# A change to a kernel

A Trainium2 kernel in Tile. Each change is traced through the code before it is run; then its result is given, and at the end why.

## The inputs

From the reference program:

~~~python
D_MODEL = 1024
BATCH = 1
SEQ = 512
DEPTH = 2
N_GROUPS = 4
GROUP_WIDTH = D_MODEL // N_GROUPS
D_MIX = N_GROUPS * GROUP_WIDTH
N_HEADS = 4
HEAD_DIM = GROUP_WIDTH // N_HEADS
CHUNK = 128
RET_CHUNK = 128
Q_BLOCK = 128
MLA_Q_LORA = D_MODEL // 4
MLA_KV_LORA = D_MODEL // 8
MLA_NOPE = HEAD_DIM
MLA_ROPE = HEAD_DIM // 2
MLA_V = HEAD_DIM
ROPE_BASE = 10000.0
D_FF = 4 * D_MODEL
EPS = 1e-6
IN_SPLIT_SIZES = (
    2 * GROUP_WIDTH,
    GROUP_WIDTH, GROUP_WIDTH, GROUP_WIDTH, GROUP_WIDTH,
    GROUP_WIDTH, GROUP_WIDTH, GROUP_WIDTH, N_HEADS,
    MLA_Q_LORA, MLA_KV_LORA, MLA_ROPE,
)
N_IN = sum(IN_SPLIT_SIZES)
IN_SPLIT_POINTS = tuple(np.cumsum(IN_SPLIT_SIZES)[:-1].tolist())
kernel_name = 'hymba_style_four_mixer_hybrid'
_drawn_inputs = setup_inputs
def setup_inputs(seed: int = 0) -> dict:
    key = jax.random.key(seed)
    ks = jax.random.split(key, 18)
    f32 = jnp.float32
    def nrm(k, shape, scale):
        return jax.random.normal(k, shape, f32) * scale
    def gain(k, shape):
        return 1.0 + 0.02 * jax.random.normal(k, shape, f32)
    return {
        'x': nrm(ks[0], (BATCH, SEQ, D_MODEL), 1.0),
        'g_mix_norm': gain(ks[1], (DEPTH, D_MODEL)),
        'w_in': nrm(ks[2], (DEPTH, D_MODEL, N_IN), D_MODEL ** -0.5),
        'b_forget': 2.0 + 0.1 * jax.random.normal(ks[3], (DEPTH, N_HEADS), f32),
        'g_sgu': gain(ks[4], (DEPTH, GROUP_WIDTH)),
        'w_spatial': nrm(ks[5], (DEPTH, N_HEADS, CHUNK, CHUNK), CHUNK ** -0.5),
        'b_spatial': gain(ks[6], (DEPTH, N_HEADS, CHUNK)),
        'g_mla_q': gain(ks[7], (DEPTH, MLA_Q_LORA)),
        'w_uq': nrm(ks[8], (DEPTH, MLA_Q_LORA, N_HEADS * (MLA_NOPE + MLA_ROPE)), MLA_Q_LORA ** -0.5),
        'g_mla_kv': gain(ks[9], (DEPTH, MLA_KV_LORA)),
        'w_ukv': nrm(ks[10], (DEPTH, MLA_KV_LORA, N_HEADS * (MLA_NOPE + MLA_V)), MLA_KV_LORA ** -0.5),
        'g_group_out': gain(ks[11], (DEPTH, D_MIX)),
        'w_out': nrm(ks[12], (DEPTH, D_MIX, D_MODEL), D_MIX ** -0.5),
        'g_ffn_norm': gain(ks[13], (DEPTH, D_MODEL)),
        'w_up': nrm(ks[14], (DEPTH, D_MODEL, D_FF), D_MODEL ** -0.5),
        'w_down': nrm(ks[15], (DEPTH, D_FF, D_MODEL), D_FF ** -0.5),
        'g_final': gain(ks[16], (D_MODEL,)),
    }
def setup_inputs(seed=0):
    import zlib
    import numpy as np
    out = dict(_drawn_inputs(seed))
    spreads = {}
    factors = {'g_sgu': 30.435,
     'b_spatial': 19.811,
     'g_mla_q': 6.762,
     'g_mla_kv': 3.573,
     'g_group_out': 2.971,
     'g_final': 8.085,
     'g_ffn_norm': 2.726}
    for name, (base, spread) in spreads.items():
        noise = np.random.default_rng([zlib.crc32(name.encode()), seed]).standard_normal(out[name].shape)
        drawn = base * np.exp(spread * noise) if base else spread * noise
        out[name] = __import__('jax').numpy.asarray(drawn.astype(out[name].dtype))
    for name, factor in factors.items():
        out[name] = (out[name] * factor).astype(out[name].dtype)
    return out
~~~

## The kernel

This version passes the check below. Parts that the changes do not touch are left out, as marked.

~~~python
from contextlib import ExitStack
import numpy as np
import concourse.bacc as bacc
import concourse.bass as bass
import concourse.tile as tile
from concourse import mybir
from concourse._compat import with_exitstack
from concourse.bass_utils import run_bass_kernel_spmd
F32 = mybir.dt.float32
F32R = mybir.dt.float32r
BF16 = mybir.dt.bfloat16
AF = mybir.ActivationFunctionType
ALU = mybir.AluOpType
AX = mybir.AxisListType
PSUM = bass.MemoryType.PSUM
P = 128
T = 512
NCH = T // P
DM = 1024
KD = DM // P
DEPTH = 2
NH = 4
HD = 64
GW = 256
DFF = 4096
EPS = 1e-6
NG2 = 420
ROPE_BASE = 10000.0
QBLK = 8
NU = 37
NW = 5
NBIG = 10
PV = {}
# ... lines 34 to 37 left out
NPV = _o
CC = {}
# ... lines 40 to 43 left out
NCC = _o
class _Tile:
    def __init__(self, od, pool, tag, bufs, shape, dtype, psum):
        self.pool, self.tag, self.bufs, self.shape, self.dtype, self.psum = pool, tag, bufs, shape, dtype, psum
        self.name = f"{tag}_{len(od.tiles)}"
        self.real = None
        self.left = 0
        self.seq = od.tag_n.setdefault(tag, [0, bufs, []])
        self.writes, self.reads = [], []
        self.held = False
        od.tiles.append(self)
    def view(self):
        n = int(np.prod(self.shape[1:]))
        return _View(self, (), 0, self.shape[0], np.arange(n, dtype=np.int32).reshape(self.shape[1:]), self.dtype)
    def get(self):
        if self.real is None:
            self.real = self.pool.tile(list(self.shape), self.dtype, tag=self.tag, bufs=self.bufs, name=self.name)
        return self.real
class _View:
    def __init__(self, tile, steps, p0, p1, idx, dtype):
        self.tile, self.steps, self.p0, self.p1, self.idx, self.dtype = tile, steps, p0, p1, idx, dtype
    @property
    def shape(self):
        return (self.p1 - self.p0,) + self.idx.shape
    def __getitem__(self, key):
        key = key if isinstance(key, tuple) else (key,)
        p0, p1, _ = key[0].indices(self.p1 - self.p0)
        idx = self.idx[key[1:]] if len(key) > 1 else self.idx
        return _View(self.tile, self.steps + (("i", key),), self.p0 + p0, self.p0 + p1, idx, self.dtype)
    def rearrange(self, pat, **kw):
        rhs = pat.split("->")[1].split()
        lhs = pat.split("->")[0].replace("(", " ( ").replace(")", " ) ").split()
        size, grp, d = dict(kw), None, 0
        for t in lhs[1:]:
            if t == "(":
                grp = []
            elif t == ")":
                n, miss = self.idx.shape[d], None
                for g in grp:
                    if g in size:
# ... lines 84 to 91 left out
            else:
                size[t] = self.idx.shape[d]
                d += 1
        out, grp = [], None
        for t in pat.split("->")[1].replace("(", " ( ").replace(")", " ) ").split()[1:]:
# ... lines 97 to 103 left out
            else:
                out.append(size[t])
        return _View(self.tile, self.steps + (("r", pat, kw),), self.p0, self.p1, self.idx.reshape(out), self.dtype)
    def bitcast(self, dt):
        return _View(self.tile, self.steps + (("c", dt),), self.p0, self.p1, self.idx, dt)
    def to_broadcast(self, shape):
        return _View(self.tile, self.steps + (("b", shape),), self.p0, self.p1, np.broadcast_to(self.idx, shape[1:]), self.dtype)
    def get(self):
        ap = self.tile.get()
        for s in self.steps:
            if s[0] == "i":
                ap = ap[s[1]]
            elif s[0] == "r":
                ap = ap.rearrange(s[1], **s[2])
            elif s[0] == "c":
                ap = ap.bitcast(s[1])
            else:
                ap = ap.to_broadcast(s[1])
        return ap
    def region(self):
        if self.tile.psum:
            return (0, P, 0, 1 << 20)
        return (self.p0, self.p1, int(self.idx.min()), int(self.idx.max()) + 1)
def _meets(a, b):
    return a[0] < b[1] and b[0] < a[1] and a[2] < b[3] and b[2] < a[3]
class _Op:
    __slots__ = ("eng", "call", "cost", "lat", "succ", "npred", "ready", "tiles", "prio", "no", "start", "unit", "alt", "table")
class _Order:
    LAT = {"pe": 200.0, "act": 150.0, "dve": 130.0, "pool": 160.0, "sp": 1900.0}
    def __init__(self, nc):
        self.eng = {"pe": nc.tensor, "act": nc.scalar, "dve": nc.vector, "pool": nc.gpsimd, "sp": nc.sync}
        self.tiles, self.tag_n, self.ops = [], {}, []
        self.prio = 0.0
        self.unit = None
    def proxy(self, name):
        od = self
        class E:
            def __getattr__(self, fn):
                return lambda *a, **k: od.record(name, fn, a, k)
        return E()
    def copy(self, out, src):
        self.either(("dve", "tensor_copy", (out, src), {}), ("act", "copy", (out, src), {}))
    def scale(self, out, src, s):
        self.either(("dve", "tensor_scalar", (out, src, s, None), {"op0": ALU.mult}), ("act", "activation", (out, src, AF.Copy), {"scale": s}))
    def either(self, a, b):
        self.record(*a)
        o = self.ops[-1]
        o.alt = {a[0]: (o.cost, o.call), b[0]: (self.cost(b[0], b[1], b[2][0], [b[2][1]], b[3]), self.caller(*b))}
    def caller(self, eng, fn, args, kw):
        e = self.eng[eng]
        def call():
            g = lambda a: a.get() if isinstance(a, _View) else a
            getattr(e, fn)(*[g(a) for a in args], **{n: g(a) for n, a in kw.items()})
        return call
    def cost(self, eng, fn, out, ins, k):
        n = int(np.prod(out.shape[1:])) if isinstance(out, _View) else 0
        ps = any(v.tile.psum for v in ins)
        if eng == "pe":
            if fn == "transpose":
                return 109.0
            a, b = [v for v in ins if not v.tile.psum][-2:]
            n = int(np.prod(b.shape[1:]))
            if a.dtype == F32:
                return 2.16 * n / 2.4 if a.shape[-1] == HD else max(4 * n / 2.4 + 4, 208.0)
            return max(n / 2.4 + 13.3, 110.0)
        ptr = any(v.shape[1:] == (1,) for v in ins[1:] + [x for x in (k.get("scale"), k.get("bias")) if isinstance(x, _View)])
        if fn == "tensor_tensor_scan":
            return 70.0 + 2.08 * n
        if eng == "dve":
            ni = max([n] + [int(np.prod(v.shape[1:])) for v in ins])
            fast = fn in ("tensor_copy", "tensor_scalar") and not ps and not out.tile.psum
            return 68.0 + (62.0 if ptr and fn != "tensor_tensor" else 0.0) + (0.52 if fast else 1.042) * ni
        if eng == "act":
            return (52.0 if ps else 94.0) + (93.0 if ptr else 0.0) + 0.833 * n + (93.0 if k.get("accum_out") is not None else 0.0)
        if fn == "memset":
            return 100.0 + 0.5 * n
        if k.get("op") == ALU.pow:
            return 300.0 + 165.0 * n
        return 133.0 + 2.13 * n
    def record(self, eng, fn, args, kw):
        outs, ins = [], list(kw.pop("beside", ()))
        for i, a in enumerate(args):
            if isinstance(a, _View):
                (outs if i == 0 else ins).append(a)
        for n, a in kw.items():
            if isinstance(a, _View):
                (outs if n == "accum_out" else ins).append(a)
        o = _Op()
        o.eng = "sp" if fn == "dma_start" else eng
        o.no = len(self.ops)
        o.prio, o.unit = self.prio, self.unit
        if fn == "dma_start":
            v = (outs + ins)[0]
            o.cost = max(400.0, v.shape[0] * np.prod(v.shape[1:]) * 4 / 350.0)
        else:
            o.cost = self.cost(eng, fn, outs[0], ins, kw)
        o.lat = self.LAT[o.eng]
        o.succ, o.npred, o.ready, o.start = [], 0, 0.0, None
        o.call = self.caller(eng, fn, args, kw)
        o.alt = None
        o.table = next((n for a, n in ((AF.Exp, "exp"), (AF.Tanh, "exp"), (AF.Ln, "ln")) if a in args), None) if eng == "act" else None
        deps = {}
        def dep(p):
            lat = p.lat
            if p.eng == o.eng == "pe":
                lat = 0.0
            elif o.eng in ("pool", "pe"):
                lat += 70.0
            deps[p.no] = max(deps.get(p.no, 0.0), lat)
        o.tiles = []
        for v, wr in [(x, False) for x in ins] + [(x, True) for x in outs]:
            t, r = v.tile, v.region()
            for p, q in t.writes:
                if p is not o and _meets(r, q):
                    dep(p)
            if wr:
                for p, q in t.reads:
                    if p is not o and _meets(r, q):
                        dep(p)
            if t not in o.tiles:
                o.tiles.append(t)
                t.left += 1
                if not t.writes:
                    t.no = len(t.seq[2])
                    t.seq[2].append(t)
            if wr:
                inside = lambda q: r[0] <= q[0] and q[1] <= r[1] and r[2] <= q[2] and q[3] <= r[3]
                t.writes = [x for x in t.writes if not inside(x[1])]
                t.reads = [x for x in t.reads if not inside(x[1])]
                t.writes.append((o, r))
            else:
                t.reads.append((o, r))
        for n, lat in deps.items():
            self.ops[n].succ.append((o, lat))
            o.npred += 1
        self.ops.append(o)
    def schedule(self):
        import heapq
        engs = ["pe", "act", "dve", "pool", "sp"]
        free = dict.fromkeys(engs, 0.0)
        cand = {e: [] for e in engs}
        live = dict.fromkeys(self.tag_n, 0)
        started = [-1]
        ev, order, tick = [], [], [0]
        def push(t, e):
            tick[0] += 1
            heapq.heappush(ev, (t, tick[0], e))
        def add(o):
            for e in o.alt or (o.eng,):
                cand[e].append(o)
                push(max(o.ready, free[e]), e)
        for o in self.ops:
            if o.npred == 0:
                add(o)
        waiting, table, first = {}, None, 1e9
        while ev:
            t, _, e = heapq.heappop(ev)
            if isinstance(e, _Tile):
                live[e.tag] -= 1
                for w in waiting.pop(e.tag, ()):
# ... lines 264 to 268 left out
            for o in cand[e]:
                if o.ready > t:
                    continue
                key = o.prio
                if o.unit is not None and e in ("act", "dve"):
                    key = o.no - (URGENT if o.unit <= started[0] + 2 else 0.0)
                if best is not None and key >= best[0]:
                    continue
                ok = True
                for x in o.tiles:
                    if x.held:
                        continue
                    used, bufs, allt = live[x.tag], x.bufs, x.seq
                    if used >= bufs:
                        ok = False
                        waiting.setdefault(x.tag, set()).add(e)
                        break
                    early = x.no - allt[0]
                    if early > AHEAD or early > 0 and bufs - used <= min(RESERVE.get(x.tag, 0), early):
                        ok = False
                        waiting.setdefault(x.tag, set()).add(e)
                        break
# ... lines 291 to 297 left out
            o = best[1]
            for x in o.alt or (e,):
                cand[x].remove(o)
            if o.alt:
                o.eng, (o.cost, o.call), o.lat = e, o.alt[e], self.LAT[e]
            o.start = t
            order.append(o)
            for x in o.tiles:
                if x.held:
                    continue
                live[x.tag] += 1
                x.held = True
                q = x.seq
                while q[0] < len(q[2]) and q[2][q[0]].held:
                    q[0] += 1
                for w in waiting.pop(x.tag, ()):
                    push(t, w)
            if e == "pe":
                first = min(first, t)
            if e == "pe" and o.unit is not None and o.unit > started[0]:
                started[0] = o.unit
                push(t, "act")
                push(t, "dve")
            end = t + o.cost * (2.0 if e == "pe" and t < first + PE_COLD else 1.0)
            if e == "act" and o.table and o.table != table:
                end += TABLE_LOAD if table else 0.0
                table = o.table
            free[e] = end
            push(end, e)
            for x in o.tiles:
                x.left -= 1
                if x.left == 0:
                    push(end + o.lat, x)
            for s, lat in o.succ:
                s.npred -= 1
                s.ready = max(s.ready, end + lat)
                if s.npred == 0:
                    add(s)
        assert len(order) == len(self.ops)
        self.total = max(free.values())
        return order
    def issue(self):
        for o in self.schedule():
            o.call()
URGENT = 1e9
TABLE_LOAD = 1300.0
PE_COLD = 4000.0
RESERVE = {"u": 16, "quad": 3, "big": 12}
AHEAD = 60
@with_exitstack
def hybrid_kernel(ctx: ExitStack, tc: tile.TileContext, xT_d, xt_d, par_d, sgu_d, gf_d, con_d, con2_d, wg2_d, win_d, wmla_d, wout_d, wup_d, wdn_d, out_d):
    nc = tc.nc
    od = _Order(nc)
    V, S, G, PE, Q = (od.proxy(n) for n in ("dve", "act", "pool", "pe", "sp"))
    const = ctx.enter_context(tc.tile_pool(name="const", bufs=1))
    wpool = ctx.enter_context(tc.tile_pool(name="wpool", bufs=1))
    up = ctx.enter_context(tc.tile_pool(name="up", bufs=1))
    sm = ctx.enter_context(tc.tile_pool(name="sm", bufs=1))
    psp = ctx.enter_context(tc.tile_pool(name="psp", bufs=1, space=PSUM))
    ctx.enter_context(tc.manual_schedule())
    def mk(pool, tag, bufs, shape, dt=F32, psum=False):
        return _Tile(od, pool, tag, bufs, shape, dt, psum).view()
    def cst(name, shape, dt=F32):
        return mk(const, name, 1, shape, dt)
    def psum(tag):
        return mk(psp, tag, {"acc": 2, "s": 3, "t": 2, "pv": 1}[tag], (P, T), psum=True)
    def u(dt=F32):
        return mk(up, "u", NU, (P, T), dt)
    def big():
        return mk(wpool, "big", NBIG, (P, 1024))
    def pair(dt=F32):
        t = big()
        t = t if dt == F32 else t.bitcast(dt)
        return t[:, 0:T], t[:, T:2 * T]
    def quad():
        return mk(up, "quad", 3, (P, 13 * P))
    def small(w=16, bufs=24):
        return mk(sm, f"sm{w}", bufs, (P, w))
    class prio:
        def __init__(self, ahead):
            self.ahead = ahead
        def __enter__(self):
            self.old = od.ahead
            od.ahead = self.ahead
        def __exit__(self, *a):
            od.ahead = self.old
    od.ahead = 0.0
    rec = od.record
    def record(*a):
        od.prio = len(od.ops) - od.ahead
        rec(*a)
    od.record = record
    def mm(out, a, b, start, stop, **kw):
        PE.matmul(out, a, b, start=start, stop=stop, **kw)
    def tr(out, a):
        PE.transpose(out, a, ident)
    def three(ps, ah, al, bh, bl, first, last, **kw):
        mm(ps, ah, bh, first, False, **kw)
        mm(ps, ah, bl, False, False, **kw)
        mm(ps, al, bh, False, last, **kw)
    chunk = lambda c: slice(c * P, (c + 1) * P)
    def split(dst_h, dst_l, src):
        S.copy(dst_h, src)
        V.tensor_tensor(dst_l, src, dst_h.bitcast(F32), op=ALU.subtract)
    nunit = [0]
    class Unit:
        def __init__(self, src, n=1024, nsplit=None, first=None, raw=None, by=None):
            k = nsplit or n
            self.no = nunit[0]
# ... lines 407 to 409 left out
            if raw is None:
                self.raw = load(src, n, first, by=by)
            self.h = mk(wpool, "wh", NW, (P, 1024), F32R)
            self.l = mk(wpool, "wl", NW, (P, 1024), F32R)
# ... lines 414 to 417 left out
            od.unit = None
    def load(src, n=1024, first=None, tile=None, by=None):
        raw = big() if tile is None else tile
        for c in ((0, n),) if first is None else ((0, first), (first, n)):
            (by or Q).dma_start(raw[:, c[0]:c[1]], src[:, c[0]:c[1]])
        return raw
    def weights(ref, n, size=1024):
        return [Unit(ref(i), size) for i in range(n)]
    class using:
        def __init__(self, unit):
            self.no = unit.no
        def __enter__(self):
            od.unit = self.no
        def __exit__(self, *a):
            od.unit = None
# ... lines 433 to 449 left out
    def C(n):
        o, w = CC[n]
        return con[:, o:o + w]
    def later(a, b):
        Q.dma_start(con[:, a:b], con_d[:, a:b])
    def PR(n, l):
        o, w = PV[n]
        return par[:, l * NPV + o:l * NPV + o + w]
# ... lines 458 to 468 left out
    for _ in range(WARM):
        mm(warm[:, 0:256], ones, state.rearrange("p a b -> p (a b)"), True, True)
    mwide = cst("mwide", (P, T))
    G.memset(mwide[:, 0:T - P], 0.0)
    def rsqrt(dst, src, scale, eps):
        n = src.shape[-1]
        ms = small()
        V.tensor_scalar(ms[:, :n], src, scale, eps, op0=ALU.mult, op1=ALU.add)
        G.tensor_tensor(dst, ms[:, :n], mhalf[:, :n], op=ALU.pow)
    def split_gain(src, g, to=None):
        h, lo = to or (u(F32R), u(F32R))
        S.activation(h, src, AF.Copy, scale=g)
        V.scalar_tensor_tensor(lo, src, g, h.bitcast(F32), op0=ALU.mult, op1=ALU.subtract)
        return h, lo
    def tok_rsqrt(acc, n, eps):
        ah, al = u(F32R), u(F32R)
        split(ah, al, acc)
        pt = psum("t")
        mm(pt, onesr, ah, True, False)
        mm(pt, onesr, al, False, True)
        ms, r = small(), small()
        for c in range(NCH):
            V.tensor_tensor_reduce(acc[:, chunk(c)], pt[:, chunk(c)], ident, 1.0 / n, eps, op0=ALU.mult, op1=ALU.add, accum_out=ms[:, c:c + 1])
        G.tensor_tensor(r[:, 0:NCH], ms[:, 0:NCH], mhalf[:, 0:NCH], op=ALU.pow)
        return r
    h4 = lambda t: t.rearrange("p (h d) -> p h d", h=NH)
    def bcast_tok(r):
        rh, rl = mk(sm, "smr", 4, (P, 4), F32R), small()
        V.tensor_copy(rh, r[:, 0:NCH])
        V.tensor_tensor(rl[:, 0:NCH], r[:, 0:NCH], rh.bitcast(F32), op=ALU.subtract)
        dh, dl = u(F32R), u(F32R)
        for d, x in ((dh, rh.bitcast(F32)), (dl, rl)):
            V.tensor_tensor(h4(d), ident[:, None, :].to_broadcast([P, NCH, P]), x[:, 0:NCH, None].to_broadcast([P, NCH, P]), op=ALU.mult)
        pb = psum("t")
        mm(pb, onesr, dh, True, False)
        mm(pb, onesr, dl, False, True)
        return pb
    h8 = lambda t: t.rearrange("p (h d) -> p h d", h=8)
    class Norm:
        def __init__(self, g):
            self.g = g
            self.h, self.l = [None] * KD, [None] * KD
            self.acc = None
        def feed(self, k):
            xk = xT(k)
            self.h[k], self.l[k] = split_gain(xk, self.g[:, k:k + 1])
            first = self.acc is None
            if first:
                self.acc = u()
            sq = self.acc if first else u()
            S.activation(sq, xk, AF.Square)
            if not first:
                (G if k < KD - 2 else V).tensor_tensor(self.acc, self.acc, sq, op=ALU.add)
        def finish(self):
            self.r = tok_rsqrt(self.acc, DM, EPS)
            self.rbc = u()
            V.tensor_copy(self.rbc, bcast_tok(self.r))
    x2 = lambda c, hf: xt[:, c, hf * T:(hf + 1) * T]
    class TokNorm:
        def __init__(self, g):
            self.g = g
            self.h, self.l = [None] * KD, [None] * KD
            self.ss = small(16)
        def feed(self, c, hf):
            S.activation(u(), x2(c, hf), AF.Square, scale=DM ** -0.5, accum_out=self.ss[:, 2 * c + hf:2 * c + hf + 1])
        def turn(self, hf):
            for k in range(4 * hf, 4 * hf + 4):
                tp = psum("t")
                for c in range(NCH):
                    tr(tp[:, chunk(c)], xt[:, c, k * P:(k + 1) * P])
                self.h[k], self.l[k] = split_gain(tp, self.g[:, k:k + 1])
        def mean(self):
            ms = small()
            V.scalar_tensor_tensor(ms[:, 0:NCH], self.ss[:, 0:8:2], EPS, self.ss[:, 1:8:2], op0=ALU.add, op1=ALU.add)
            return ms
        def square(self):
            self.r2 = small()
            V.reciprocal(self.r2[:, 0:NCH], self.mean()[:, 0:NCH])
        def finish(self):
            self.r = small()
            G.tensor_tensor(self.r[:, 0:NCH], self.mean()[:, 0:NCH], mhalf[:, 0:NCH], op=ALU.pow)
            self.rbc = u()
            V.tensor_copy(self.rbc, bcast_tok(self.r))
    def tok_group(us, ncols, nrm, evac, banks):
        kper = KD // len(us)
        step = len(banks)
        for c0 in range(0, NCH, step):
# ... lines 556 to 563 left out
            for i in range(step):
                evac(c0 + i, ps[i])
    def feat_tile(w, ks, evac, m, o0=0, bank="acc"):
        ps = psum(bank)
        nk = len(ks)
        for k in range(nk):
            o = o0 + k * P
            with using(w):
                three(ps, w.h[:, o:o + P], w.l[:, o:o + P], ks[k][0], ks[k][1], k == 0, k == nk - 1)
        evac(m, ps)
    def attention(terms, vtile, grp):
        ys = []
        for pr in range(2):
            pv = psum("pv")
            PTs = []
            for hh in range(2):
                h = 2 * pr + hh
                PT = quad()
# ... lines 582 to 609 left out
        V.tensor_tensor(s0, s0, s1, op=ALU.add)
# ... lines 611 to 618 left out
    def tok_to_feat(yt, grp):
        out = []
        for m in range(2):
            tp = psum("t")
            for c in range(NCH):
                tr(tp[:, chunk(c)], yt(c)[:, chunk(m)])
            out.append(split_gain(tp, grp[:, m:m + 1]))
        return out
    def std_heads(src, dst, eps):
        st = small(16)
        V.tensor_reduce(st[:, 0:4], h4(src), AX.X, ALU.add)
        V.tensor_scalar(st[:, 4:8], st[:, 0:4], -1.0 / HD, None, op0=ALU.mult)
        V.tensor_tensor(h4(dst), h4(src), st[:, 4:8, None].to_broadcast([P, NH, HD]), op=ALU.add)
        sq = u()
        S.activation(sq[:, 0:256], dst, AF.Square)
        V.tensor_reduce(st[:, 8:12], h4(sq[:, 0:256]), AX.X, ALU.add)
        rsqrt(st[:, 12:16], st[:, 8:12], 1.0 / HD, eps)
        V.tensor_tensor(h4(dst), h4(dst), st[:, 12:16, None].to_broadcast([P, NH, HD]), op=ALU.mult)
# ... lines 637 to 642 left out
    for l in range(DEPTH):
# ... lines 644 to 652 left out
        def evac_g2(c, ps):
            z = u()
            S.activation(z[:, :NG2], ps[:, :NG2], AF.Copy, scale=mix.r[:, c:c + 1])
            V.tensor_tensor(f[:, c * 4:c * 4 + 4], z[:, 0:4], PR("bf", l), op=ALU.add)
            sq = u()
            S.activation(sq[:, 0:256], z[:, 4:260], AF.Square, accum_out=ssq[:, c:c + 1])
            S.activation(sq[:, 256:384], z[:, 260:388], AF.Square, accum_out=ssq[:, 4 + c:5 + c])
            z2[c] = z
# ... lines 661 to 663 left out
        S.activation(e, ab, AF.Exp, scale=-1.0)
        S.activation(e, e, AF.Ln, bias=1.0)
        S.activation(small(16), e, AF.Exp)
        V.scalar_tensor_tensor(lf, f, 0.0, e, op0=ALU.min, op1=ALU.subtract)
# ... lines 668 to 718 left out
        for pr in range(2):
            ps = psum("s")
            o = pr * P
            three(ps, mkv.h[:, o:o + P], mkv.l[:, o:o + P], cT[2][0], cT[2][1], True, True)
            k0, k1 = u(), u()
            od.copy(k0[0:64], ps[0:64])
# ... lines 725 to 728 left out
        for c2 in range(2):
            v = u()
            ps = psum("s")
            for cc in range(2):
                cs = chunk(2 * c2 + cc)
                three(ps[:, cc * 256:(cc + 1) * 256], cT[2][0][:, cs], cT[2][1][:, cs], mkv.h[:, 256:512], mkv.l[:, 256:512], True, True)
            od.copy(v, ps)
            vD += [v[:, 0:256], v[:, 256:512]]
# ... lines 737 to 777 left out
        def evac_v(c, ps):
            S.activation(vCB[c], ps, AF.Copy, scale=mix.r[:, c:c + 1])
        tok_group(weights(lambda i: win_d[l, 8 + i], 4), 512, mix, evac_v, ["acc"])
        with prio(CAHEAD):
            yC = attention(lambda h: tC[h], lambda c: vCB[c], grp[:, 4:6])
# ... lines 783 to 789 left out
        def evac_b(c, ps):
            dr = small(8, 4)
            V.tensor_scalar(dr, C("dec")[:, c * 8:(c + 1) * 8], mix.r[:, c:c + 1], None, op0=ALU.mult)
            z, a, b = u(), qkB[c], u()
            V.tensor_tensor(h8(z), h8(ps), dr[:, :, None].to_broadcast([P, 8, HD]), op=ALU.mult)
            cs = slice(c * HD, (c + 1) * HD)
            V.tensor_tensor(h8(a), h8(z), C("cosb")[:, None, cs].to_broadcast([P, 8, HD]), op=ALU.mult)
            sb = C("sinb")[:, None, cs].to_broadcast([P, 8, HD])
            V.tensor_tensor(h8(b)[:, :, 0:32], h8(z)[:, :, 32:64], sb[:, :, 0:32], op=ALU.mult)
            V.tensor_tensor(h8(b)[:, :, 32:64], h8(z)[:, :, 0:32], sb[:, :, 32:64], op=ALU.mult)
            V.tensor_tensor(a, a, b, op=ALU.add)
        tok_group(weights(lambda i: win_d[l, 4 + i], 4), 512, mix, evac_b, ["acc"])
        gate = [None] * NCH
        def evac_g(c, ps):
            rh = small(8, 4)
            r = mix.r[:, c:c + 1]
            V.tensor_scalar(rh[:, 0:1], r, 0.5, None, op0=ALU.mult)
            gz, th = u(), u()
            S.activation(gz[:, 0:256], ps[:, 0:256], AF.Copy, scale=r)
            S.activation(th[:, 0:256], ps[:, 0:256], AF.Tanh, scale=rh[:, 0:1])
            V.scalar_tensor_tensor(gz[:, 0:256], th[:, 0:256], 1.0, gz[:, 0:256], op0=ALU.add, op1=ALU.mult)
            gate[c] = gz
        tok_group(weights(lambda i: win_d[l, 12 + i], 2), 256, mix, evac_g, ["acc"])
        yB = []
        for c in range(NCH):
# ... lines 815 to 822 left out
            for p in range(2):
                for hh in range(2):
                    mm(ss[hh][:, p * P:(p + 1) * P], qt[half[hh], 256 + p * P:256 + (p + 1) * P], qt[half[hh], p * P:(p + 1) * P], True, True)
            for hh in range(2):
                V.tensor_tensor(h4(pt)[:, hh:NH:2], ss[hh][:, 0:256].rearrange("p (h t) -> p h t", h=2), tri[:, None, :].to_broadcast([P, 2, P]), op=ALU.mult)
            po = psum("s")
            for p in range(2):
                if c:
                    mm(po[:, p * P:(p + 1) * P], qt[:, p * P:(p + 1) * P], state[:, p], True, False)
                for hh in range(2):
                    h = 2 * p + hh
                    mm(po[:, h * HD:(h + 1) * HD], pt[:, h * P:(h + 1) * P], vb[:, 256 + h * HD:256 + (h + 1) * HD], c == 0, c == 0 or hh == 1)
            if c < NCH - 1:
                kv = psum("t")
                for p in range(2):
                    mm(kv[:, p * P:(p + 1) * P], a[:, 256 + p * P:256 + (p + 1) * P], vb[:, 256 + p * P:256 + (p + 1) * P], True, True)
                kv3 = kv[:, 0:256].rearrange("p (a b) -> p a b", a=2)
                for q in range(2):
# ... lines 841 to 851 left out
            rsqrt(st[:, 1:2], st[:, 0:1], 1.0 / GW, 4.0 * EPS)
            od.scale(yb, yb, st[:, 1:2])
            yB.append(yb)
        yBT = tok_to_feat(lambda c: yB[c], grp[:, 2:4])
        ua = quad()[:, 0:1024].rearrange("p (c d) -> p c d", c=NCH)
        va = quad()[:, 0:1024].rearrange("p (h c d) -> p h c d", h=NH, c=NCH)
        def evac_a(c, ps):
            z, w = u(), u()
            r = mix.r[:, c:c + 1]
            S.activation(z, ps, AF.Copy, scale=r)
            S.activation(w, ps, AF.Square, scale=r)
            V.tensor_scalar(w, w, 0.044715, 1.0, op0=ALU.mult, op1=ALU.add)
            V.tensor_tensor(w, w, z, op=ALU.mult)
            S.activation(w, w, AF.Tanh, scale=(2.0 / np.pi) ** 0.5)
            V.scalar_tensor_tensor(z[:, 256:512], w[:, 256:512], 1.0, z[:, 256:512], op0=ALU.add, op1=ALU.mult)
            V.scalar_tensor_tensor(ua[:, c], w[:, 0:256], 1.0, z[:, 0:256], op0=ALU.add, op1=ALU.mult)
            std_heads(z[:, 256:512], w[:, 0:256], 4.0 * EPS)
            V.tensor_tensor(va[:, :, c], h4(w[:, 0:256]), h4(sgu[:, l * GW:(l + 1) * GW]), op=ALU.mult)
        tok_group(weights(lambda i: win_d[l, 14 + i], 4), 512, mix, evac_a, ["acc"])
        ya = quad()[:, 0:1024].rearrange("p (c d) -> p c d", c=NCH)
        for p in range(2):
            pm = psum("s")
            for hh in range(2):
                h = 2 * p + hh
                mm(pm[:, hh * 256:(hh + 1) * 256], wsT[:, chunk(h)], va[:, h].rearrange("p c d -> p (c d)"), True, True)
            for hh in range(2):
                h = 2 * p + hh
# ... lines 879 to 886 left out
        for c in range(NCH):
            od.scale(ya[:, c], ya[:, c], st[:, 4 + c:5 + c])
        yAT = tok_to_feat(lambda c: ya[:, c], grp[:, 0:2])
        nrm = TokNorm(PR("ffn", l))
        nout = [0]
        def out_group(units, ks, last=False):
            for hf in range(2):
                us = [Unit(wout_d[l, un]) for un in units[hf]]
                for c in range(NCH):
                    ps = psum(rot[nout[0] % 5])
                    nout[0] += 1
                    for k in range(len(ks)):
                        w, o = us[k // 2], k % 2 * T
                        with using(w):
                            three(ps, ks[k][0][:, chunk(c)], ks[k][1][:, chunk(c)], w.h[:, o:o + T], w.l[:, o:o + T], k == 0, k == len(ks) - 1)
                    V.tensor_tensor(x2(c, hf), ps, x2(c, hf), op=ALU.add)
                    if last:
                        nrm.feed(c, hf)
                if last:
                    nrm.turn(hf)
        out_group([[0, 1], [2, 3]], yD + yC)
        out_group([[4], [5]], yBT)
        out_group([[6], [7]], yAT, True)
        nrm.square()
        fin = l + 1 == DEPTH
        nxt = TokNorm(None if fin else PR("mix", l + 1))
        kin = list(zip(nrm.h, nrm.l))
        nq = DFF // P // QBLK
        if fin:
            gf = load(gf_d)
        quarters = [{} for _ in range(nq)]
        def ups(qf):
            X = quarters[qf]
            def part(t):
                kk, g, jj = t // 4, t // 2 % 2, t % 2
                def evac(m, ps):
                    a = u()
                    od.either(("act", "activation", (a, ps, AF.Relu), {}), ("dve", "tensor_scalar", (a, ps, 0.0, None), {"op0": ALU.max}))
                    for hf in range(2):
                        key = f"{hf + 1}{kk + 1}", g
                        if not jj:
                            X[key] = u()
                        dst, a2 = X[key][:, jj * 256:jj * 256 + 256], a[:, hf * 256:hf * 256 + 256]
                        od.either(("act", "activation", (dst, a2, AF.Square), {}), ("dve", "tensor_tensor", (dst, a2, a2), {"op": ALU.mult}))
                feat_tile(Unit(wup_d[l, qf * QBLK + t]), kin, evac, t, bank=rot2[t % 4])
            return [lambda t=t: part(t) for t in range(QBLK)]
        def downs(qf):
            X = quarters[qf]
            W = lambda g, b: wdn_d[l, qf, g, b]
            R, B, E = {}, [None] * 2, [None] * 2
            def product(x, raws, bank, first, done):
                xs = []
                for g in range(2):
                    h, lo = u(F32R), u(F32R)
                    split(h, lo, X[x, g])
                    xs.append((h, lo))
                ws = [Unit(None, raw=raws[g]) for g in range(2)]
                for p in range(2):
                    ps = bank(p)
                    for g in range(2):
                        for jj in range(2):
                            o = jj * 256 + p * P
                            w, cs = ws[g], slice(jj * T, (jj + 1) * T)
                            with using(w):
                                three(ps, xs[g][0][:, o:o + P], xs[g][1][:, o:o + P], w.h[:, cs], w.l[:, cs],
                                      first and g == 0 and jj == 0, g == 1 and jj == 1, skip_group_check=True)
                    done(p, ps)
            def bank(banks, tag):
                def get(p):
                    banks[p] = banks[p] or psum(tag)
                    return banks[p]
                return get
            def add(c, hf, ps, done=False):
                V.scalar_tensor_tensor(x2(c, hf), ps, nrm.r2[:, c:c + 1], x2(c, hf), op0=ALU.mult, op1=ALU.add)
                if done and qf == nq - 1:
                    nxt.feed(c, hf)
                    if hf + 1 == 2 and fin:
                        finish(c)
            def finish(c):
                ms, r = small(), small()
                gained = [x2(c, 0), u()]
                for hf in range(2):
                    V.tensor_tensor(gained[hf], x2(c, hf), gf[:, hf * T:(hf + 1) * T], op=ALU.mult)
                V.tensor_scalar(ms[:, 0:1], nxt.ss[:, 2 * c:2 * c + 1], nxt.ss[:, 2 * c + 1:2 * c + 2], EPS, op0=ALU.add, op1=ALU.add)
                G.tensor_tensor(r[:, 0:1], ms[:, 0:1], mhalf[:, 0:1], op=ALU.pow)
                V.tensor_scalar(gained[1], gained[1], r[:, 0:1], None, op0=ALU.mult)
                Q.dma_start(out_d[:, c, T:2 * T], gained[1])
                S.activation(gained[0], gained[0], AF.Copy, scale=r[:, 0:1])
                S.dma_start(out_d[:, c, 0:T], gained[0])
            def fetch(*blocks):
                for b in blocks:
                    R[b] = [load(W(g, b), tile=quad()[:, 0:1024] if b == 1 else None) for g in range(2)]
            def diff(dst, a, b, op=ALU.subtract):
                for g in range(2):
                    V.tensor_tensor(dst(g), a(g), b(g), op=op)
            Xv = lambda k: lambda g: X[k, g]
            Rv = lambda k: lambda g: R[k][g]
            def p1():
                fetch(0)
                product("11", R[0], bank(B, "acc"), True, lambda p, ps: add(p, 0, ps))
            def p2():
                fetch(2)
                product("12", R[2], lambda p: psum("t"), True, lambda p, ps: add(p, 0, ps, True))
            def p6():
                fetch(1, 3)
                for g in range(2):
                    X["S3", g] = u()
                diff(Xv("S3"), Xv("11"), Xv("21"))
                diff(Rv(1), Rv(1), Rv(0))
                diff(Rv(3), Rv(3), Rv(1))
                diff(Xv("21"), Xv("21"), Xv("22"), ALU.add)
                diff(Xv("11"), Xv("21"), Xv("11"))
                product("11", R[3], bank(B, None), False, lambda p, ps: add(p + 2, 0, ps))
            def p7():
                diff(Rv(0), Rv(3), Rv(0))
                product("S3", R[0], bank(E, "s"), True, lambda p, ps: add(p + 2, 1, ps))
            def p4():
                fetch(2)
                diff(Rv(2), Rv(2), Rv(3))
                product("22", R[2], bank(E, None), False, lambda p, ps: add(p + 2, 0, ps, True))
                if qf == nq - 1 and not fin:
                    nxt.turn(0)
            def p5():
                product("21", R[1], bank(B, None), False, lambda p, ps: add(p + 2, 1, ps, True))
            def p3():
                fetch(3)
                diff(Xv("12"), Xv("12"), Xv("11"))
                product("12", R[3], bank(B, None), False, lambda p, ps: add(p, 1, ps, True))
                if qf == nq - 1 and not fin:
                    nxt.turn(1)
            return [p1, p2, p6, p7, p4, p5, p3]
        for part in ups(0):
            part()
        for qf in range(nq):
            a, b = downs(qf), ups(qf + 1) if qf + 1 < nq else []
            for i in range(max(len(a), len(b))):
                for part in b[i:i + 1] + a[i:i + 1]:
                    part()
        mix = nxt
    od.issue()
CAHEAD = 0.0
WARM = 5
def _constants():
    f = np.float32
    con = np.zeros((P, NCC), f)
    def put(n, a):
        o, w = CC[n]
        con[:, o:o + w] = a.reshape(P, w)
    i = np.arange(P)
    put("ident", np.eye(P, dtype=f))
    put("tri", (i[:, None] <= i[None, :]).astype(f))
    pos = np.arange(T, dtype=f)
    def ang(half):
        inv = np.power(ROPE_BASE, -np.arange(half) / half).astype(f)
        a = (pos[:, None] * inv[None, :]).astype(np.float64)
        return np.cos(a), np.sin(a)
    cb, sb = ang(HD // 2)
    tok = lambda a: a.reshape(NCH, P, -1).transpose(1, 0, 2)
    put("cosb", tok(np.concatenate([cb, cb], 1)))
    put("sinb", tok(np.concatenate([-sb, sb], 1)))
    lg = np.log1p(-np.exp2(-5.0 - np.arange(NH)))
    e = (np.arange(T)[:, None] + 1.0) * lg[None, :]
    put("dec", tok(np.concatenate([np.exp(e), np.exp(-e) * HD ** -0.5], 1)))
    ck, sk = ang(16)
    put("cosk", tok(np.concatenate([ck, ck], 1)))
    put("sink", tok(np.concatenate([-sk, sk], 1)))
    sc = 96.0 ** -0.5
    rope = np.concatenate([ck, ck, -sk, sk], 1).T * sc
    nope = np.full((64, T), sc)
    put("tab0", np.concatenate([nope, rope], 0))
    put("tab1", np.concatenate([rope, nope], 0))
    con2 = np.where(i[None, :] <= i[:, None], 0.0, -1e30).astype(f)
    return con, con2
def _layout(inp):
    g = {k: np.asarray(v) for k, v in inp.items()}
    f = np.float32
# ... lines 1063 to 1072 left out
    def units(w, kper):
        K, n = w.shape
        return w.reshape(K // (P * kper), kper, P, n).transpose(0, 2, 1, 3).reshape(-1, P, kper * n)
    wi, wg2, win, wmla, wout, wup, wdn = g["w_in"], [], [], [], [], [], []
    for l in range(DEPTH):
# ... lines 1078 to 1094 left out
        rows = g["w_out"][l].reshape(4, 2, P, 2, T)
        wout.append(np.stack([rows[gi, :, :, hf].transpose(1, 0, 2).reshape(P, 1024) for gi, hf in
                              ((3, 0), (2, 0), (3, 1), (2, 1), (1, 0), (1, 1), (0, 0), (0, 1))]))
        wup.append(g["w_up"][l].reshape(KD, P, DFF // P, P).transpose(2, 1, 0, 3).reshape(DFF // P, P, 1024))
# ... lines 1099 to 1106 left out
def kernel(**inputs):
    arrays = _layout(inputs)
    nc = bacc.Bacc("TRN2", target_bir_lowering=False, num_devices=1)
    args = [nc.dram_tensor(n, a.shape, mybir.dt.from_np(a.dtype), kind="ExternalInput").ap() for n, a in arrays.items()]
    args.append(nc.dram_tensor("out", (P, NCH, DM), F32, kind="ExternalOutput").ap())
    with tile.TileContext(nc) as tc:
        hybrid_kernel(tc, *args)
    r = run_bass_kernel_spmd(nc, [arrays], core_ids=[0])
    o = r.results[0]["out"]
    return np.ascontiguousarray(o.transpose(1, 0, 2).reshape(T, DM))[None]
~~~

## The check

Each version is built for the chip and then run in the instruction-level simulator with its race detector on. The run must end, and the outputs must be finite and agree with the reference within bounds. A version can fail by a data race, a semaphore race, a deadlock, NaN or inf, wrong values, a read of memory that it has not written, or a refusal by the build. The simulator fills memory that was never written with NaN and refuses most reads of bytes that still belong to an earlier tile. Tile gives a tile its slot at its first write; tiles of one tag take their slots in the order in which the code first writes them, while other ready work may be reordered; a deadlock over slots is found when the kernel is built.

## Change 1, to the kernel above

~~~diff
--- before.py
+++ after.py
@@ -189,15 +189,16 @@
             if isinstance(a, _View):
                 (outs if n == "accum_out" else ins).append(a)
         o = _Op()
-        o.eng = "sp" if fn == "dma_start" else eng
+        adds = fn == "dma_start" and "accum_op" in kw
+        o.eng = "pool" if adds else "sp" if fn == "dma_start" else eng
         o.no = len(self.ops)
         o.prio, o.unit = self.prio, self.unit
         if fn == "dma_start":
             v = (outs + ins)[0]
-            o.cost = max(400.0, v.shape[0] * np.prod(v.shape[1:]) * 4 / 350.0)
+            o.cost = 1000.0 if adds else max(400.0, v.shape[0] * np.prod(v.shape[1:]) * 4 / 350.0)
         else:
             o.cost = self.cost(eng, fn, outs[0], ins, kw)
-        o.lat = self.LAT[o.eng]
+        o.lat = ADD_LAT if adds else self.LAT[o.eng]
         o.succ, o.npred, o.ready, o.start = [], 0, 0.0, None
         o.call = self.caller(eng, fn, args, kw)
         o.alt = None
@@ -340,6 +341,7 @@
         for o in self.schedule():
             o.call()
 URGENT = 1e9
+ADD_LAT = 10000.0
 TABLE_LOAD = 1300.0
 PE_COLD = 4000.0
 RESERVE = {"u": 16, "quad": 3, "big": 12}
@@ -933,7 +935,7 @@
         def downs(qf):
             X = quarters[qf]
             W = lambda g, b: wdn_d[l, qf, g, b]
-            R, B, E = {}, [None] * 2, [None] * 2
+            R, B, E, fed = {}, [None] * 2, [None] * 2, []
             def product(x, raws, bank, first, done):
                 xs = []
                 for g in range(2):
@@ -960,7 +962,8 @@
                 V.scalar_tensor_tensor(x2(c, hf), ps, nrm.r2[:, c:c + 1], x2(c, hf), op0=ALU.mult, op1=ALU.add)
                 if done and qf == nq - 1:
                     nxt.feed(c, hf)
-                    if hf + 1 == 2 and fin:
+                    fed.append(c)
+                    if fed.count(c) == 2 and fin:
                         finish(c)
             def finish(c):
                 ms, r = small(), small()
@@ -973,48 +976,55 @@
                 Q.dma_start(out_d[:, c, T:2 * T], gained[1])
                 S.activation(gained[0], gained[0], AF.Copy, scale=r[:, 0:1])
                 S.dma_start(out_d[:, c, 0:T], gained[0])
-            def fetch(*blocks):
-                for b in blocks:
-                    R[b] = [load(W(g, b), tile=quad()[:, 0:1024] if b == 1 else None) for g in range(2)]
+            def fetch(name, b, tile=None):
+                R[name] = [load(W(g, b), tile=tile and tile()) for g in range(2)]
             def diff(dst, a, b, op=ALU.subtract):
                 for g in range(2):
-                    V.tensor_tensor(dst(g), a(g), b(g), op=op)
-            Xv = lambda k: lambda g: X[k, g]
-            Rv = lambda k: lambda g: R[k][g]
+                    V.tensor_tensor(X[dst, g], X[a, g], X[b, g], op=op)
+            def plus(name, src):
+                for g in range(2):
+                    G.dma_start(R[name][g], W(g, src) if isinstance(src, int) else R[src][g], accum_op=ALU.add)
+            def negate(name):
+                for g in range(2):
+                    S.activation(R[name][g], R[name][g], AF.Copy, scale=-1.0)
             def p1():
-                fetch(0)
-                product("11", R[0], bank(B, "acc"), True, lambda p, ps: add(p, 0, ps))
+                fetch("A", 0)
+                product("11", R["A"], bank(B, "acc"), True, lambda p, ps: add(p, 0, ps))
+                fetch("B", 3)
+                negate("B")
+                fetch("C", 1, lambda: quad()[:, 0:1024])
+                plus("C", "B")
+                negate("A")
+                plus("A", 1)
             def p2():
-                fetch(2)
-                product("12", R[2], lambda p: psum("t"), True, lambda p, ps: add(p, 0, ps, True))
-            def p6():
-                fetch(1, 3)
+                fetch("D", 2)
+                product("12", R["D"], lambda p: psum("t"), True, lambda p, ps: add(p, 0, ps, True))
+                plus("B", "A")
+            def p7():
                 for g in range(2):
                     X["S3", g] = u()
-                diff(Xv("S3"), Xv("11"), Xv("21"))
-                diff(Rv(1), Rv(1), Rv(0))
-                diff(Rv(3), Rv(3), Rv(1))
-                diff(Xv("21"), Xv("21"), Xv("22"), ALU.add)
-                diff(Xv("11"), Xv("21"), Xv("11"))
-                product("11", R[3], bank(B, None), False, lambda p, ps: add(p + 2, 0, ps))
-            def p7():
-                diff(Rv(0), Rv(3), Rv(0))
-                product("S3", R[0], bank(E, "s"), True, lambda p, ps: add(p + 2, 1, ps))
+                diff("S3", "21", "11")
+                diff("21", "21", "22", ALU.add)
+                diff("N2", "11", "21")
+                product("S3", R["C"], bank(E, "s"), True, lambda p, ps: add(p + 2, 1, ps))
+            def p6():
+                product("N2", R["B"], bank(B, None), False, lambda p, ps: add(p + 2, 0, ps))
+                plus("B", 2)
+            def p5():
+                product("21", R["A"], bank(B, None), False, lambda p, ps: add(p + 2, 1, ps, True))
             def p4():
-                fetch(2)
-                diff(Rv(2), Rv(2), Rv(3))
-                product("22", R[2], bank(E, None), False, lambda p, ps: add(p + 2, 0, ps, True))
+                product("22", R["B"], bank(E, None), False, lambda p, ps: add(p + 2, 0, ps, True))
                 if qf == nq - 1 and not fin:
                     nxt.turn(0)
-            def p5():
-                product("21", R[1], bank(B, None), False, lambda p, ps: add(p + 2, 1, ps, True))
             def p3():
-                fetch(3)
-                diff(Xv("12"), Xv("12"), Xv("11"))
-                product("12", R[3], bank(B, None), False, lambda p, ps: add(p, 1, ps, True))
+                fetch("F", 3)
+                diff("12", "12", "N2", ALU.add)
+                product("12", R["F"], bank(B, None), False, lambda p, ps: add(p, 1, ps, True))
                 if qf == nq - 1 and not fin:
                     nxt.turn(1)
-            return [p1, p2, p6, p7, p4, p5, p3]
+            for g in range(2):
+                X["N2", g] = X["11", g]
+            return [p1, p2, p7, p6, p5, p4, p3]
         for part in ups(0):
             part()
         for qf in range(nq):
~~~

### Trace

1. The hunks, in order.
 - `record`: a DMA carrying `accum_op` is modelled on engine "pool", with cost 1000 and latency `ADD_LAT`.
 - `ADD_LAT = 10000.0` is a new module global.
 - `downs`: a new list `fed`.
 - `add`: `finish(c)` is triggered by `fed.count(c) == 2` instead of by hf 1.
 - `fetch` now takes a name, a block and an optional tile maker (tags "big", "quad"). `diff` works on X keys. `plus` issues accumulating DMAs from G. `negate` is an in-place ScalarE copy with scale -1.
 - The parts p1 to p3 are rewritten. They touch raw tiles A, B, D, F ("big") and C ("quad"), PSUM banks B ("acc") and E ("s"), and the X tiles ("u").
 - `X["N2", g]` aliases `X["11", g]`, and the order becomes p1, p2, p7, p6, p5, p4, p3.

2. `record`. `adds = fn == "dma_start" and "accum_op" in kw`. For `G.dma_start(R[name][g], ..., accum_op=ALU.add)` the first argument is a `_View` and goes to `outs`. A view source goes to `ins`; a DRAM AP is neither. The else-branch's `v` is not needed for an add. `caller` uses the original `eng` "pool", so `nc.gpsimd.dma_start` is called, and `ADD_LAT` exists by call time. `S.dma_start` in `finish` has no `accum_op` and stays "sp". This hunk is consistent.

3. Is the instruction legal? The Trainium skill's DMA page ties per-element accumulation to DMAs issued from GpSimd, and `plus` uses G. Both sides are F32 and neither is PSUM. Each tile is [128, 1024], with a contiguous row of 4 KiB. One destination element is named once. The build has nothing here to refuse that the printed lines show.

4. Does the weight arithmetic still hold? Old p1 and p2 give X11·W0 + X12·W2, so W0..W3 are W11, W12, W21, W22. New trace:
 - `fetch("B", 3)`, `negate("B")`: B = -W22.
 - `fetch("C", 1)`, `plus("C","B")`: C = W12 - W22.
 - `negate("A")`, `plus("A", 1)`: A = W12 - W11.
 - p2's `plus("B","A")`: B = -W22 + W12 - W11, the negative of the old R[3].
 - p6's `plus("B", 2)`: B = W21 - W22 + W12 - W11, equal to the old R[2] - R[3].

5. The X side. p7: S3 = X21 - X11, then 21 = X21 + X22, then N2 = X11 - 21, which is the negative of the old S2.
 - p7: (X21 - X11)(W12 - W22) equals the old (X11 - X21)(W22 - W12).
 - p6: (-S2)(-T2) equals the old product.
 - p5: the sum times W12 - W11, as before.
 - p4: X22·(W21 - T2), as before.
 - p3: X12 + N2 = X12 - S2, times W22 from the fresh tile F.
 All signs cancel.

6. Is the alias N2 set before 11 exists, or does it overwrite 11 too early? The loop runs when `downs(qf)` is called. For qf 0, `ups(0)` has run completely. For qf 1, the loop of `max(7, 8) = 8` trips has run all eight `ups` parts. N2 overwrites 11 only in p7, after p1's `split` of 11 and after S3 read it. 21 is updated after S3 read the old value. Nothing later wants the original X11. Closed.

7. PSUM accumulation. B starts in p1 with first=True on "acc", then p6, p5 and p3 accumulate: P1, P1+P6, +P5, +P3. The old order on B was also p1, p6, p5, p3. E starts in p7 on "s" and p4 accumulates. `bank(E, "s")` runs before `bank(E, None)`, so the None tag is never used to make a tile. On B and E the start flag is only on g == 0, jj == 0 of p1 and p7, covering 512 columns of the bank. The `add` targets are unchanged: rows 2,3 half 1 get E in p7 and B in p5; half 0 gets B in p6 and E in p4.

8. Does `finish` or `turn` run too soon? In the last quarter p2 feeds (0,0),(1,0); p5 feeds (2,1),(3,1); p4 feeds (2,0),(3,0); p3 feeds (0,1),(1,1). So rows 2 and 3 reach count 2 in p4, and rows 0 and 1 in p3. After p4 no `add` touches rows 2, 3. Both `nxt.ss` columns are written by then. `turn(0)` after p4 sees all four half-0 rows final; `turn(1)` after p3 sees half 1. The old test on hf 1 would have been wrong with p5 before p4; the count closes it.

9. Can an accumulate race? That page warns that an accumulate's destination is read and later written with nothing holding the bytes, and that two DMAs on one queue are unordered.
 - `negate("A")` writes A after p1's Unit reads; the accumulate on A follows a write of the same bytes.
 - `plus("C","B")` reads B, and `plus("B","A")` writes B: a write after read between two DMAs.
 - `plus("B","A")` reads A, written by the DMA `plus("A", 1)`: a read after write.
 - `plus("B", 2)` follows the p6 Unit splits, which read B after the first add landed.
 Every pair shares a named tile that both the recorder's `dep` and the Tile layer's tracking see as operands. Treating the destination only as a write still makes the accumulate wait on the earlier write and readers. W in DRAM is only read.

10. Slots. Per quarter "big" formerly gave 10 tiles to the blocks; now A, B, D, F give 8. In code order A and B (4 tiles) live across the quarter, D or F adds 2, and a `wup` raw adds one at a time: about 7 of 10. The "big" rule `bufs - used <= min(12, early)` keeps a slot for every earlier unheld tile, so early loads cannot starve them. "quad": C takes 2 of 3 from p1 to p7; the SGU tiles are dead by then. S3 costs 2 "u", as before. No pool size grew, so no space sum is needed.

11. Could the longer life of E cause a stall? E now spans p7 to p4, three further `ups` parts. "s" has 3 slots, E holds 2, so one stays free for a feature tile, which drains by its own evacuation. "wh" has 5 slots and no reserve: F's Units could be split ahead of B's, which wait 10 µs on an add. F's matmuls need p5, hence p6, hence two slots. Two F Units leave three, but next-quarter Units might also come early. Part of `schedule` is left out. The same kind of look-ahead existed before; this remains the residual doubt.

12. Does the Pool queue form a cycle? Issue follows the simulated topological order on every engine, so a Pool DMA waiting on ScalarE's negate waits only for something issued earlier. `pow` operations merely queue behind it.

13. Rounding: negation is exact and the adds remain fp32 sums of the same terms in another order, so the differences are of fp32 size.

14. Weighing: no certain fault was found. The riskiest new access is `plus("B","A")`, an SBUF-to-SBUF accumulate reading A just after another DMA added into it; it is closed by both tiles being operands of the tracked `G.dma_start(R[name][g], ...)`. A slot stall over "wh" is the main alternative. The forecast is a pass.

Verdict before the run: it passes the check (chance of passing: 77 in 100).

### Result

The version passed the check. It also gave the right result on a Trainium2 chip.

## Why change 1 passed

A near version read memory that it had not written, or went out of bounds:

~~~text
RuntimeError: Attempt to read data for sbuf tensor sm16_1684_9834 (id: 1700) accessed memory that's potentially conflicting with
  - sm16_1166_5426 (line 60, id: 963)
~~~

From that version to this one:

~~~diff
--- before.py
+++ after.py
@@ -936,5 +936,5 @@
             X = quarters[qf]
             W = lambda g, b: wdn_d[l, qf, g, b]
-            R, B, E = {}, [None] * 2, [None] * 2
+            R, B, E, fed = {}, [None] * 2, [None] * 2, []
             def product(x, raws, bank, first, done):
                 xs = []
@@ -963,5 +963,6 @@
                 if done and qf == nq - 1:
                     nxt.feed(c, hf)
-                    if hf + 1 == 2 and fin:
+                    fed.append(c)
+                    if fed.count(c) == 2 and fin:
                         finish(c)
             def finish(c):
~~~

The reorder was most likely to break the final normalisation. `return [p1, p2, p7, p6, p5, p4, p3]` puts p5 before p4, so in the last quarter rows 2 and 3 finish half 1 first (p5) and half 0 second (p4). Rows 0 and 1 still end with half 1 (p2, then p3).

`finish(c)` reads both `nxt.ss` columns, 2c and 2c+1, and both halves of `x2`. `if fed.count(c) == 2 and fin:` starts it only after both halves are fed, whichever comes last. The recorder cannot supply this order, because a read recorded before a write takes no dependency on it.

The near version kept `if hf + 1 == 2 and fin:`. There `finish(2)` is recorded in p5, when column 4 of `nxt.ss` has no write yet; p4 feeds it later. `nxt.ss` comes from `small(16)`, tag `sm16`, and the message reports an `sm16` tile read while its bytes still belong to an earlier `sm16` tile. That tile must be `nxt.ss`: the differing lines only move `finish(c)`, and its other `sm16` tiles, `ms` and `r`, are written there before they are read. The message does not name the column.

The rule, for most reads every byte that the read covers written under its tile before that read, comes from the check and the message. The accumulating DMAs hold because they are issued from `G`, as the Trainium skill's DMA page requires, and their tiles are tracked operands.

The trace in hindsight. The forecast was right. Step 8 decided it: it listed the feeds of p2, p5, p4 and p3, and stated that the hf test would be wrong with p5 before p4, which is the near version's fault.

Step 3 is false at "Each tile is [128, 1024]": C is `quad()[:, 0:1024]`, a view of a tile of 13·128 = 1664 columns. The access is still 4 KiB contiguous per row, so the finding stands.

The sign algebra and the 10 against 8 "big" tiles recount correctly. Step 10's peak of about 7 leaves out `gf = load(gf_d)`, a "big" tile that lives through every quarter of the last layer; there the same count gives 8 of 10, which still fits. Step 13's "the same terms in another order" is not exact for C: the old `R[0]` took W11 in and out again, and C is W12 - W22 alone; the difference is still of fp32 size.

Step 11 leaned on `schedule`, partly left out, and on the unprinted `rot2`; its doubt over "wh" slots is settled, since the build found no deadlock. The legality and ordering of the accumulates in steps 3 and 9 are settled by the check and the chip run.

To carry over. When partial products are reordered, list for each output row which half is added last, and check that the step that consumes the row starts on both halves being done, not on one fixed half.
